# A change to a kernel

A Trainium2 kernel in Tile for eight cores. Each change is traced through the code before it is run; then its result is given, and at the end why.

## The inputs

From the reference program:

~~~python
D_MODEL = 1024
BATCH = 1
SEQ = 1024
DEPTH = 1
CHUNK = 64
Q_BLOCK = 128
PLE_DIM = 256
GDN_HEADS = 4
GDN_DK = 128
GDN_DV = 128
GDN_CONV = 4
MLA_HEADS = 4
MLA_NOPE = 128
MLA_ROPE = 64
MLA_V = 128
MLA_Q_LORA = 384
MLA_KV_LORA = 256
ROPE_THETA = 10000.0
D_FF = 2816
FFN_CONV = 3
ALPHA = (2.0 * DEPTH) ** 0.25
BETA = (8.0 * DEPTH) ** -0.25
NORM_EPS = 1e-6
GDN_QK = GDN_HEADS * GDN_DK
GDN_VW = GDN_HEADS * GDN_DV
D_IN = 2 * GDN_QK + 2 * GDN_VW + 2 * GDN_HEADS + MLA_Q_LORA + MLA_KV_LORA + MLA_ROPE
D_MIX = GDN_VW + MLA_HEADS * MLA_V
kernel_name = "hybrid_gdn_mla_convffn_deepnorm"
_drawn_inputs = setup_float32
def setup_float32(seed: int = 0) -> dict:
    key = jax.random.key(0)
    ks = jax.random.split(key, 24)
    f32 = jnp.float32
    L = DEPTH
    def nrm(k, shape, scale):
        return jax.random.normal(k, shape, f32) * scale
    dt = jnp.exp(jax.random.uniform(ks[5], (L, GDN_HEADS), f32, math.log(1e-3), math.log(1e-1)))
    return {
        "x": nrm(ks[0], (BATCH, SEQ, D_MODEL), 1.0),
        "p": nrm(ks[1], (L, BATCH, SEQ, PLE_DIM), 1.0),
        "w_in": nrm(ks[2], (L, D_MODEL, D_IN), D_MODEL ** -0.5),
        "gdn_conv_w": nrm(ks[3], (L, GDN_CONV, 2 * GDN_QK + GDN_VW), GDN_CONV ** -0.5),
        "gdn_a_log": jnp.log(jax.random.uniform(ks[4], (L, GDN_HEADS), f32, 1.0, 16.0)),
        "gdn_dt_bias": dt + jnp.log(-jnp.expm1(-dt)),
        "gdn_norm_g": 1.0 + nrm(ks[6], (L, GDN_DV), 0.02),
        "mla_q_norm_g": 1.0 + nrm(ks[7], (L, MLA_Q_LORA), 0.02),
        "mla_w_q_up": nrm(ks[8], (L, MLA_Q_LORA, MLA_HEADS * (MLA_NOPE + MLA_ROPE)), MLA_Q_LORA ** -0.5),
        "mla_kv_norm_g": 1.0 + nrm(ks[9], (L, MLA_KV_LORA), 0.02),
        "mla_w_kv_up": nrm(ks[10], (L, MLA_KV_LORA, MLA_HEADS * (MLA_NOPE + MLA_V)), MLA_KV_LORA ** -0.5),
        "w_out": nrm(ks[11], (L, D_MIX, D_MODEL), BETA * D_MIX ** -0.5),
        "ln1_g": 1.0 + nrm(ks[12], (L, D_MODEL), 0.02),
        "ln1_b": nrm(ks[13], (L, D_MODEL), 0.02),
        "ffn_w_up": nrm(ks[14], (L, D_MODEL, 2 * D_FF), D_MODEL ** -0.5),
        "ffn_conv_w": nrm(ks[15], (L, FFN_CONV, 2 * D_FF), FFN_CONV ** -0.5),
        "ffn_conv_b": nrm(ks[16], (L, 2 * D_FF), 0.01),
        "ffn_w_down": nrm(ks[17], (L, D_FF, D_MODEL), BETA * D_FF ** -0.5),
        "ple_w_gate": nrm(ks[18], (L, D_MODEL, D_MODEL), D_MODEL ** -0.5),
        "ple_b_gate": nrm(ks[19], (L, D_MODEL), 0.01),
        "ple_w_proj": nrm(ks[20], (L, PLE_DIM, D_MODEL), BETA * PLE_DIM ** -0.5),
        "ln2_g": 1.0 + nrm(ks[21], (L, D_MODEL), 0.02),
        "ln2_b": nrm(ks[22], (L, D_MODEL), 0.02),
    }
def setup_float32(seed=0):
    import zlib
    import numpy as np
    out = dict(_drawn_inputs(seed))
    spreads = {}
    factors = {'gdn_a_log': 2.87,
     'gdn_norm_g': 39.16,
     'mla_q_norm_g': 8.0,
     'mla_kv_norm_g': 8.0,
     'ln1_g': 2.844,
     'ln1_b': 2.722,
     'ffn_conv_b': 8.0,
     'ple_b_gate': 200.0,
     'ln2_g': 20.707,
     'ln2_b': 21.331}
    for name, (base, spread) in spreads.items():
        noise = np.random.default_rng([zlib.crc32(name.encode()), seed]).standard_normal(out[name].shape)
        drawn = base * np.exp(spread * noise) if base else spread * noise
        out[name] = __import__('jax').numpy.asarray(drawn.astype(out[name].dtype))
    for name, factor in factors.items():
        out[name] = (out[name] * factor).astype(out[name].dtype)
    return out
def setup_inputs():
    return {k: jnp.asarray(v).astype(jnp.bfloat16) for k, v in setup_float32(0).items()}
~~~

## The kernel

This version passes the check below. Parts that the changes do not touch are left out, as marked.

~~~python
import ml_dtypes
import numpy as np
import concourse.bass as bass
from concourse import mybir
F32 = mybir.dt.float32
BF = mybir.dt.bfloat16
ALU = mybir.AluOpType
ACT = mybir.ActivationFunctionType
AX = mybir.AxisListType
RG = [list(range(8))]
ALPHA = 2.0**0.25
EPS = 1e-6
# ... lines 13 to 15 left out
KB = 1024
# ... lines 17 to 20 left out
def _tables():
# ... lines 22 to 35 left out
    ropet = np.concatenate([cos, sin], 1).astype(np.float32)
    ct = np.concatenate([cos, cos], 1).T.reshape(64, 8, 128).transpose(1, 0, 2)
    st = np.concatenate([-sin, sin], 1).T.reshape(64, 8, 128).transpose(1, 0, 2)
# ... lines 39 to 53 left out
class _Region:
    def __init__(self, pool, base, end):
        self.pool, self.at, self.end = pool, base, end
    def tile(self, shape, dtype, name, bufs=1):
        n = 4 if dtype == F32 else 2
        for d in shape[1:]:
            n *= d
        n = (n + 31) // 32 * 32
        off = self.at
        self.at += n * bufs
        assert self.at <= self.end, (name, self.at, self.end)
        return self.pool.tile(shape, dtype, name=name, offset=off, bufs=bufs), off
def kernel(tc, ins, outs):
    nc = tc.nc
    V, S, G, T = nc.vector, nc.scalar, nc.gpsimd, nc.tensor
    ins = {k: v[tuple(slice(None) for _ in v.shape)] for k, v in ins.items()}
    I = {k: v[0] for k, v in ins.items()}
    pid = nc.sync.partition_id()
    constb_h, ropet_h, ropef_h, mk_h, ind_h, sel_h = [nc.inline_tensor(a, name=f"tbl{i}") for i, a in enumerate(_tables())]
    sync_dep = mybir.DependencyInfo(mybir.DependencyClass.Sync, mybir.DependencyReason.DATA)
# ... lines 74 to 76 left out
    def mm(out, l, r, start, stop, **kw):
        return T.matmul(out, l, r, start=start, stop=stop, **kw)
    def bc(ap, axis, n):
        a = ap.unsqueeze(axis)
        sh = list(a.shape)
        sh[axis] = n
        return a.to_broadcast(sh)
    nosync = mybir.DependencyInfo(mybir.DependencyClass.NoSync, mybir.DependencyReason.DATA)
# ... lines 85 to 94 stand in the diff
    with tc.sbuf_pool(name="sb", bufs=1) as pool, tc.psum_pool(name="psA", bufs=4) as psA, tc.psum_pool(
        name="psB", bufs=1
    ) as psB:
        def bankA():
            return psA.tile([128, 512], F32, name="bankA")
        def bankB():
            return psB.tile([128, 512], F32, name="bankB", bufs=4, offset=0)
        def tbankA():
            return psA.tile([128, 8, 128], BF, name="tbankA", tag="bankA")
        def tbankB():
            return psB.tile([128, 8, 128], BF, name="tbankB", tag="bankB", bufs=4, offset=0)
        oA, oB = 0, 13 * KB
        oC = oB + 32 * KB
        oD = oC + 16 * KB
        oE = oD + 44160
        top = 212800
        RA = _Region(pool, oA, oB)
        A = lambda shape, dt, name: RA.tile(shape, dt, name)[0]
        x_t = A([128, 1024], BF, "x_t")
        cb = A([128, 9, 128], BF, "cb")
        sel = A([128, 9], F32, "sel")
        colsE = A([128, 48], F32, "colsE")
        colsF = A([128, 22], F32, "colsF")
# ... lines 118 to 121 left out
        ones = A([128, 128], BF, "ones")
        eps_c = A([128, 1], F32, "eps_c")
        hl128 = A([128, 1], F32, "hl128")
        ident = cb[:, 0, :]
        Uinc = cb[:, 1, :]
        at = lambda shape, dt, name, off: pool.tile(shape, dt, name=name, offset=off)
        WUP = [128, 8, 2, 256]
        w_out = at([128, 8, 1024], BF, "w_out", oB)
        w_pg = at([128, 8, 1024], BF, "w_pg", oB + 16 * KB)
        wup, wdn = [None] * 11, [None] * 11
# ... lines 132 to 149 stand in the diff
            _Region(pool, eG1, eG2),
            _Region(pool, eG2, eM),
            _Region(pool, eM, eC),
            _Region(pool, eC, top),
        )
        G1 = lambda shape, dt, name, bufs=1: R1.tile(shape, dt, name, bufs)[0]
        G2 = lambda shape, dt, name, bufs=1: R2.tile(shape, dt, name, bufs)[0]
        M = lambda shape, dt, name, bufs=1: RM.tile(shape, dt, name, bufs)[0]
        C = lambda shape, dt, name, bufs=1: RC.tile(shape, dt, name, bufs)[0]
        Q4 = [128, 4, 128]
# ... lines 160 to 169 stand in the diff
            ld(tl[:, :, t0 : t0 + b - a], I["w_in"][:, a:b].rearrange("(k p) n -> p k n", p=128))
        rowsE = M([48, 128], BF, "rowsE")
        rowsF = M([22, 128], BF, "rowsF")
# ... lines 173 to 192 stand in the diff
        G.dma_start(out=rowsF[0:3, :], in_=ins["mla_q_norm_g"].rearrange("o (c f) -> (o c) f", f=128))
        G.dma_start(out=rowsF[3:5, :], in_=ins["mla_kv_norm_g"].rearrange("o (c f) -> (o c) f", f=128))
        G.dma_start(out=rowsF[5:6, :], in_=ins["gdn_norm_g"])
        G.dma_start(out=rowsF[6:14, :], in_=ins["ln1_g"].rearrange("o (c f) -> (o c) f", f=128))
        G.dma_start(out=rowsF[14:22, :], in_=ins["ln1_b"].rearrange("o (c f) -> (o c) f", f=128))
        w_qu = M([128, 3, 768], BF, "w_qu")
        w_kv = M([128, 2, 1024], BF, "w_kv")
        p_t = M([128, 256], BF, "p_t")
        w_pp, oPP = RM.tile([128, 2, 1024], BF, "w_pp")
        ropef = M([64, 2, 128], F32, "ropef")
        ld(w_qu[:], I["mla_w_q_up"].rearrange("(k p) n -> p k n", p=128))
        ld(w_kv[:], I["mla_w_kv_up"].rearrange("(k p) n -> p k n", p=128))
        nc.sync.dma_start(out=ropef[:], in_=ropef_h[bass.ds(pid * 64, 64), :].rearrange("p (a b) -> p a b", b=128))
# ... lines 206 to 222 stand in the diff
            warm = bankB()
            for _ in range(n):
                mm(warm[:, 0:128], ones[:], ones[:], True, True)
        warmup(24)
        tb = tbankA()
        for k in range(8):
            T.transpose(tb[:, k, :], x_t[:, k * 128 : (k + 1) * 128], ident)
# ... lines 230 to 248 left out
        f512 = lambda name: pool.tile([128, 512], F32, name=name, tag="f512", offset=oF, bufs=3)
        oF = eG1 + 25 * KB
        def proj(base, wt, bank, grp, st):
            if grp[0] == 0:
                st["ps"] = bank()
            elif grp[0] == 3:
                st["ps"] = bank()
            ps = st["ps"]
            for d in grp:
                n = d % 3
                for k in range(8):
                    mm(ps[:, n * 131 : (n + 1) * 131], wt[:, k, d * 128 : (d + 1) * 128], xT[:, k, :], k == 0, k == 7)
            if grp[-1] == 2:
                V.tensor_copy(pT[:, base : base + 3, :].rearrange("p a b -> p (a b)"), ps[:, 0:393])
            if grp[-1] == 3:
                S.copy(pT[:, base + 3, :], ps[:, 0:131])
        def conv(base, bank, grp, st):
            if grp[0] == 0:
                st["cv"] = bank()
            cv = st["cv"]
            for d in grp:
                for j in range(4):
                    mm(cv[:, d * 128 : (d + 1) * 128], diag[:, base + d, j, :], pT[:, base + d, j : j + 128], j == 0, j == 3)
        def silu_into(dst, src):
            e1, l1 = f512("e1"), f512("l1")
            S.activation(e1[:], src, ACT.Exp, scale=-1.0)
            S.activation(l1[:], e1[:], ACT.Ln, bias=1.0)
            S.activation(e1[:], l1[:], ACT.Exp, scale=-1.0)
# ... lines 277 to 307 stand in the diff
        gB = G1([128, 2, 4, 128], BF, "gB")
# ... lines 309 to 350 stand in the diff
            mm(ps_c[:, 4:8], ones[:], ghl[:, n, :], n == 0, n == 1)
        cc = G1([128, 8], F32, "cc")
# ... lines 353 to 417 stand in the diff
            pg3 = ps_g[p][:, 0:256].rearrange("p (a b) -> p a b", b=128)
            NN[p] = at([128, 2, 2, 128], BF, f"NN{p}", oNN + p * 1024)
            V.tensor_tensor(GT[:, hs_, :], pg3, Eq[:, hs_, :], ALU.mult)
            V.tensor_tensor(NN[p][:, 0], pg3, El8[:, hs_, :], ALU.mult)
            V.tensor_tensor(NN[p][:, 1], GT[:, hs_, :], bc(cb[:, 3, :], 1, 2), ALU.mult)
            for l in range(4):
                G.tensor_tensor(CT[l][:, hs_, :], GT[:, hs_, :], bc(cb[:, 5 + l, :], 1, 2), ALU.mult)
# ... lines 425 to 430 left out
        def apply(p, left, rt_):
            ps = bankA()
            mm(ps[:], ident, f4(left), True, False)
            for d in range(2):
                mm(rg(ps, 0, d), left[:, 1, d, :], rt_(d), False, False)
                mm(rg(ps, 1, d), rt_(d), left[:, 1, d, :], False, d == 1)
            nx = newXX(p)
            cp(p, f4(nx), ps[:])
            return nx
        rhsu = G2([128, 4, 256], BF, "rhsu")
        kdq = G2([128, 4, 256], BF, "kdq")
        vT = G2(Q4, BF, "vT")
        qT = G2(Q4, BF, "qT")
        base = G2([128, 4, 256], BF, "base")
# ... lines 445 to 447 left out
        def f_vconv():
            conv(8, bankB, (0, 1, 2, 3), sv)
            silu_into(flat(vT), sv["cv"][:])
        def f_tbk():
# ... lines 452 to 454 left out
            V.tensor_tensor(rhsu[:, :, 0:128], tbk[:, 0:4, :], bc(ex[:, 0:4], 2, 128), ALU.mult)
            V.tensor_tensor(kdq[:, :, 0:128], tbk[:, 0:4, :], bc(ex[:, 8:12], 2, 128), ALU.mult)
        def f_r0():
            ps_r0 = bankB()
            for h in range(4):
                o = ps_r0[:, h * 128 : (h + 1) * 128]
                mm(o, gB[:, 0, h, :], Uinc, True, False)
                mm(o, gB[:, 1, h, :], Uinc, False, True)
            S.activation(flat(egr), ps_r0[:], ACT.Exp)
            G.tensor_tensor(base[:, :, 0:128], bc(ident, 1, 4), bc(ex[:, 4:8], 2, 128), ALU.mult)
        def f_tbv():
            tbv = tbankB()
            for h in range(4):
                T.transpose(tbv[:, h, :], vT[:, h, :], ident)
            V.tensor_tensor(rhsu[:, :, 128:256], tbv[:, 0:4, :], bc(sb[:], 2, 128), ALU.mult)
        def f_qconv():
            conv(0, bankB, (0, 1, 2, 3), sq_)
            silu_into(flat(qT), sq_["cv"][:])
            V.tensor_tensor(base[:, :, 128:256], qT[:], egr[:], ALU.mult)
            G.tensor_tensor(qsq[:], qT[:], qT[:], ALU.mult)
        def f_qk():
# ... lines 476 to 479 left out
        def f_qn():
# ... lines 481 to 485 left out
        cqh, oCqh = RM.tile([128, 384], BF, "cqh")
        cqT = M([128, 3, 128], BF, "cqT")
        wqs = M([128, 3, 4, 64], BF, "wqs")
        wkT = at([128, 8, 128], BF, "wkT", oHalo)
        qn = A(Q4, BF, "qn")
        rr = [None, None]
# ... lines 492 to 501 stand in the diff
                G.tensor_copy(wqs[:, k, :, 32:64], wv[:, k, :, 128:160])
            tbq = tbankB()
            for k in range(3):
                T.transpose(tbq[:, k, :], cqh[:, k * 128 : (k + 1) * 128], ident)
            V.tensor_tensor(cqT[:], tbq[:, 0:3, :], bc(colsF[:, 0:3], 2, 128), ALU.mult)
        def f_wkT():
# ... lines 508 to 512 left out
        def f_qnope():
# ... lines 514 to 518 left out
        def f_qrope(i):
            ps = bankB()
            for h in range(4):
                for k in range(3):
                    l = w_qu[:, k, h * 192 + 128 : h * 192 + 192] if i == 0 else wqs[:, k, h, :]
                    mm(ps[0:64, h * 128 : (h + 1) * 128], l, cqT[:, k, :], k == 0, k == 2)
            rr[i] = f512(f"rr{i}")[0:64, :].rearrange("p (a b) -> p a b", b=128)
            V.tensor_tensor(rr[i], ps[0:64, :].rearrange("p (a b) -> p a b", b=128), bc(ropef[:, i, :], 1, 4), ALU.mult)
            if i == 1:
                G.tensor_tensor(qr[0:64], rr[0], rr[1], ALU.add)
        def f_qa(l):
            ps = bankB()
# ... lines 531 to 560 stand in the diff
                mm(rg(ps, 0, d), NN[p][:, 1, d, :], NN[p][:, 0, d, :], True, True)
# ... lines 562 to 568 stand in the diff
                mm(ps[:, d * 128 : (d + 1) * 128], W2[p][:, 1, d, :], W2[p][:, 0, d, :], True, True)
# ... lines 570 to 595 stand in the diff
                mm(ps[:, d * 256 : (d + 1) * 256], XX[p][:, 1, d, :], rhsu[:, 2 * p + d, :], True, True)
# ... lines 597 to 633 stand in the diff
        mx = M([128, 4, 4], F32, "mx")
        ol = at([128, 4, 2, 128], BF, "ol", oEgr)
        def scores(h):
            sc = psB.tile([128, 1024], F32, name=f"sc{h % 2}", offset=(h % 2) * 4096)
            for n in range(2):
                o = sc[:, n * 512 : (n + 1) * 512]
                for l in range(2):
                    mm(o, qa[:, l, h, :], KV[:, n * 4 : n * 4 + 4, 256 + l * 128 : 384 + l * 128], l == 0, False)
                mm(o, qr[:, h, :], KR[:, n * 512 : (n + 1) * 512], False, True)
            V.reduce_max(mx[:, h, 0:1], sc[:], AX.X)
            V.tensor_scalar(mx[:, h, 1:2], mx[:, h, 0:1], -SC, None, ALU.mult)
            P = PTP[:, 4096 + (h % 2) * 1024 : 5120 + (h % 2) * 1024]
            S.activation(P, sc[:], ACT.Exp, bias=mx[:, h, 1:2], scale=SC, accum_out=mx[:, h, 2:3])
            V.reciprocal(mx[:, h, 3:4], mx[:, h, 2:3])
            V.tensor_scalar(P, P, mx[:, h, 3:4], None, ALU.mult)
# ... lines 649 to 657 left out
        def olat(h):
            ps = bankA()
            for l in range(2):
                for r in range(8):
                    mm(ps[:, l * 128 : (l + 1) * 128], KV[:, r, l * 128 : (l + 1) * 128], PT[:, h, r, :], r == 0, r == 7)
            V.tensor_tensor(ol[:, h], ps[:, 0:256].rearrange("p (a b) -> p a b", b=128), bc(colsF[:, 3:5], 2, 128), ALU.mult)
        def wvup(h):
            ps = bankA()
# ... lines 666 to 695 stand in the diff
        for h in range(4):
            mm(ps_o[:, h * 128 : (h + 1) * 128], kdq[:, h, 128:256], uu[:, h, :], h == 0, False, skip_group_check=True)
        for h in range(4):
            mm(
                ps_o[:, h * 128 : (h + 1) * 128],
                CTt[:, h, :],
# ... lines 702 to 738 left out
        for n in range(2):
            ps = bankB()
            for k in range(2):
                mm(ps[:], ptT[:, k, :], w_pp[:, k, n * 512 : (n + 1) * 512], k == 0, k == 1)
            S.copy(pp[:, n * 512 : (n + 1) * 512], ps[:])
        tb = tbankB()
        for n in range(2):
# ... lines 746 to 755 stand in the diff
        y1, oY1 = RL.tile([128, 1024], F32, "y1")
        bs = L([128, 2, 6], F32, "bs")
        mv = L([128, 4], F32, "mv")
        for n in range(2):
            ps = bankA()
# ... lines 761 to 770 left out
        for n in range(2):
            sl = slice(n * 512, (n + 1) * 512)
            V.tensor_scalar(xh[:, sl], y1[:, sl], mv[:, 0:1], mv[:, 3:4], ALU.subtract, ALU.mult)
        hW = L([128, 8, 130], BF, "hW")
        tb = tbankA()
        for k in range(8):
            T.transpose(tb[:, k, :], xh[:, k * 128 : (k + 1) * 128], ident)
            if k % 2:
# ... lines 779 to 788 stand in the diff
        hs = L([128, 8, 2], BF, "hs")
        V.tensor_copy(hs[:], hW[:, :, 128:130])
        hr = L([128, 8, 16], BF, "hr")
        with tc.collective(replica_groups=RG, shared_outs=[hr[:]], sems=1) as c4:
            (r4,) = c4.sems
            c4.remote_dma_broadcast_einops(hr[:], hs[:].rearrange("p a b -> p (a b)"), remote_sem=r4, repeat="R p f -> S p R f")
            c4.wait_inc(r4, 16, acquire=[hr[:]])
# ... lines 796 to 818 left out
        RL.at = oSg + 768
# ... lines 820 to 860 left out
        with tc.collective(
            replica_groups=RG,
            shared_outs=[e[:] for e in (evs.append(at([128, 8, 512], BF, "every0", oD)) or evs.append(at([128, 8, 512], BF, "every1", oD + 8 * KB)) or evs)],
            sems=2,
        ) as c5:
            for n in range(2):
# ... lines 867 to 870 left out
                c5.remote_dma_broadcast_einops(evs[n][:], fin[:], remote_sem=c5.sems[n], repeat="R p f -> S p R f")
            for n in range(2):
                c5.wait_inc(c5.sems[n], 16, acquire=[evs[n][:]])
                nc.sync.dma_start(out=orow[:, :, n * 512 : (n + 1) * 512], in_=evs[n][:])
~~~

## The check

Each version is built for the chip and then run in the instruction-level simulator with its race detector on. The run must end, and the outputs must be finite and agree with the reference within bounds. A version can fail by a data race, a semaphore race, a deadlock, NaN or inf, wrong values, a read of memory that it has not written, or a refusal by the build. The simulator fills memory that was never written with NaN and refuses most reads of bytes that still belong to an earlier tile. Tile gives a tile its slot at its first write; tiles of one tag take their slots in the order in which the code first writes them, while other ready work may be reordered; a deadlock over slots is found when the kernel is built.

## Change 1, to the kernel above

~~~diff
--- before.py
+++ after.py
@@ -85,10 +85,14 @@
     def after(inst, prev):
         tc.add_manual_dep(inst.ins, prev.ins.name, nosync, reason="activation table order")
         return inst
+    def last_send():
+        return next(i.name for i in reversed(nc.cur_bb.bb.instructions) if type(i).__name__.startswith("InstRemoteDMABroadcast"))
     flat = lambda t: t[:].rearrange("p a b -> p (a b)")
     bulk = []
-    def ld(dst, src):
+    def ld(dst, src, behind=None):
         i = nc.sync.dma_start(out=dst, in_=src)
+        if behind is not None:
+            tc.add_manual_dep(i.ins, behind, sync_dep, reason="leave the queue to the exchange")
         if len(bulk) >= 3:
             tc.add_manual_dep(i.ins, bulk[-3], sync_dep, reason="keep the queue short ahead of the exchanges")
         bulk.append(i.ins.name)
@@ -132,18 +136,18 @@
         for j in range(2):
             wup[j] = at(WUP, BF, f"wup{j}", oC + j * 8 * KB)
         w_k = at([128, 8, 512], BF, "w_k", oD)
-        w_ab = at([128, 8, 712], BF, "w_ab", oD + 8192)
+        w_ab = at([128, 8, 704], BF, "w_ab", oD + 8192)
         w_v = at([128, 8, 512], BF, "w_v", oD + 19584)
         w_q = at([128, 8, 512], BF, "w_q", oD + 27776)
         w_z = at([128, 8, 512], BF, "w_z", oD + 35968)
-        def load_wup(j, off=None):
+        def load_wup(j, off=None, behind=None):
             if off is not None:
                 wup[j] = at(WUP, BF, f"wup{j}", off)
             for g in range(2):
                 c0 = g * 2816 + j * 256
-                ld(wup[j][:, :, g, :], I["ffn_w_up"][:, c0 : c0 + 256].rearrange("(k p) n -> p k n", p=128))
+                ld(wup[j][:, :, g, :], I["ffn_w_up"][:, c0 : c0 + 256].rearrange("(k p) n -> p k n", p=128), behind)
         def load_wdn(j):
-            wdn[j] = at([128, 2, 1024], BF, f"wdn{j}", oE + j * 4 * KB)
+            wdn[j] = at([128, 2, 1024], BF, f"wdn{j}", oE + (j + (j > 4)) * 4 * KB)
             ld(wdn[j][:], I["ffn_w_down"][j * 256 : (j + 1) * 256, :].rearrange("(k p) n -> p k n", p=128))
         eG1, eG2, eM, eC = oE, oE + 31 * KB, oE + 54 * KB, oE + 86 * KB
         R1, R2, RM, RC = (
@@ -160,10 +164,10 @@
         V.memset(ones[:], 1.0)
         V.memset(eps_c[:], EPS)
         V.memset(hl128[:], float(-0.5 * np.log(128.0)))
-        S.preload_act_table_set("silu_and_others")
+        i_set6a = S.preload_act_table_set("natural_log_exp_and_others")
         diag_, oDiag = RC.tile([128, 6144], BF, "diag")
         diag = diag_[:].rearrange("p (i j c) -> p i j c", j=4, c=128)
-        pT, oPT = RC.tile([128, 12, 131], BF, "pT")
+        pT = C([128, 12, 131], BF, "pT")
         xT = C([128, 8, 131], BF, "xT")
         halo, oHalo = RM.tile([3, 1024], BF, "halo")
         def load_win(tl, a, b, t0=0):
@@ -173,20 +177,22 @@
         rowsL = M([88, 2, 128], BF, "rowsL")
         ropet = M([128, 64], F32, "ropet")
         ad = M([128, 2, 4], BF, "ad")
+        w_b8 = M([128, 8, 8], BF, "w_b8")
         qr = M([66, 4, 128], BF, "qr")
         KR = M([66, 1024], BF, "KR")
         nc.sync.dma_start(out=x_t[:], in_=I["x"][bass.ds(pid * 128, 128), :])
         nc.sync.dma_start(out=cb[:, 0, :], in_=constb_h[:, 0:128])
+        nc.sync.dma_start(out=w_b8[:], in_=I["w_in"][:, 2048:2056].rearrange("(k p) n -> p k n", p=128))
         nc.sync.dma_start(out=rowsE[:], in_=I["gdn_conv_w"].rearrange("t (c f) -> (t c) f", f=128))
         nc.sync.dma_start(out=halo[:], in_=I["x"][bass.ds((pid * 128 + 1021) % 1024, 3), :])
         nc.sync.dma_start(out=sel[:], in_=sel_h[bass.ds(pid * 128, 128), :])
         load_win(w_k, 512, 1024)
-        load_win(w_ab, 2048, 2760)
         nc.sync.dma_start(out=cb[:, 1:9, :], in_=constb_h[:, 128:1152].rearrange("p (a b) -> p a b", b=128))
+        load_win(w_v, 1024, 1536)
+        load_win(w_ab, 2056, 2760)
         nc.sync.dma_start(out=ropet[:], in_=ropet_h[bass.ds(pid * 128, 128), :])
         nc.sync.dma_start(out=KR[64:66, :], in_=mk_h[bass.ds(pid * 2, 2), :])
         nc.sync.dma_start(out=qr[64:66, :, :], in_=ind_h[:, :, :])
-        load_win(w_v, 1024, 1536)
         load_win(w_q, 0, 512)
         G.dma_start(out=ad[:, 0, :], in_=ins["gdn_a_log"].to_broadcast([128, 4]))
         G.dma_start(out=ad[:, 1, :], in_=ins["gdn_dt_bias"].to_broadcast([128, 4]))
@@ -206,17 +212,16 @@
         load_win(w_z, 1536, 2048)
         nc.sync.dma_start(out=p_t[:], in_=I["p"][0])
         ld(w_pp[:], I["ple_w_proj"].rearrange("(k p) n -> p k n", p=128))
-        for h in range(2):
-            ld(w_out[:, 4 - 4 * h : 8 - 4 * h, :], I["w_out"][512 - 512 * h : 1024 - 512 * h, :].rearrange("(k p) n -> p k n", p=128))
+        def load_w_out(h, behind=None):
+            ld(w_out[:, 4 * h : 4 * h + 4, :], I["w_out"][512 * h : 512 * h + 512, :].rearrange("(k p) n -> p k n", p=128), behind)
+        def load_w_pg(h, behind=None):
+            ld(w_pg[:, 4 * h : 4 * h + 4, :], I["ple_w_gate"][512 * h : 512 * h + 512, :].rearrange("(k p) n -> p k n", p=128), behind)
+        load_w_out(0)
         cwr = I["ffn_conv_w"].rearrange("t (c f) -> (t c) f", f=128)
         nc.sync.dma_start(out=rowsL[:, 0, :], in_=cwr[0:88, :])
         nc.sync.dma_start(out=rowsL[0:44, 1, :], in_=cwr[88:132, :])
         nc.sync.dma_start(out=rowsL[44:88, 1, :], in_=ins["ffn_conv_b"].rearrange("o (c f) -> (o c) f", f=128))
         nc.sync.dma_start(out=bgate[:], in_=ins["ple_b_gate"])
-        for h in range(2):
-            ld(w_pg[:, 4 * h : 4 * h + 4, :], I["ple_w_gate"][512 * h : 512 * h + 512, :].rearrange("(k p) n -> p k n", p=128))
-        for j in range(2):
-            load_wup(j)
         manual = tc.manual_schedule(engines={mybir.EngineType.PE})
         manual.__enter__()
         def warmup(n):
@@ -277,31 +282,24 @@
             V.tensor_tensor(dst, src, e1[:], ALU.mult)
         kT = G1(Q4, BF, "kT")
         sk, sv, sq_ = {}, {}, {}
-        proj(4, w_k, bankA, (0, 1, 2), sk)
-        proj(4, w_k, bankA, (3,), sk)
-        conv(4, bankA, (0, 1, 2, 3), sk)
-        i_silu = S.activation(flat(kT), sk["cv"][:], ACT.Silu)
-        i_set6 = after(S.preload_act_table_set("natural_log_exp_and_others"), i_silu)
-        ps_abq = bankB()
+        ps_ab = bankB()
         for k in range(8):
-            mm(ps_abq[:, 0:392], xT[:, k, 3:131], w_ab[:, k, 0:392], k == 0, k == 7)
-        abq = M([128, 392], F32, "abq")
-        V.tensor_copy(abq[:, 0:8], ps_abq[:, 0:8])
+            mm(ps_ab[:, 0:8], xT[:, k, 3:131], w_b8[:, k, :], k == 0, k == 7)
         ab = G1([128, 8], F32, "ab")
-        V.tensor_tensor(ab[:, 0:4], abq[:, 0:4], ad[:, 1, :], ALU.add)
-        V.tensor_scalar(ab[:, 4:8], abq[:, 4:8], -1.0, None, ALU.mult)
+        V.tensor_tensor(ab[:, 0:4], ps_ab[:, 0:4], ad[:, 1, :], ALU.add)
+        V.tensor_scalar(ab[:, 4:8], ps_ab[:, 4:8], -1.0, None, ALU.mult)
         nab = G1([128, 8], F32, "nab")
         V.scalar_tensor_tensor(nab[:], ab[:], -1.0, ab[:], ALU.mult, ALU.min)
-        after(S.activation(nab[:], nab[:], ACT.Exp), i_set6)
+        after(S.activation(nab[:], nab[:], ACT.Exp), i_set6a)
         S.activation(nab[:], nab[:], ACT.Ln, bias=1.0)
         sp = G1([128, 8], F32, "sp")
         V.scalar_tensor_tensor(sp[:], ab[:], 0.0, nab[:], ALU.max, ALU.add)
         ea = G1([128, 4], F32, "ea")
-        after(S.activation(ea[:], ad[:, 0, :], ACT.Exp), i_set6)
+        i_ea = after(S.activation(ea[:], ad[:, 0, :], ACT.Exp), i_set6a)
         g = G1([128, 4], F32, "g")
         V.scalar_tensor_tensor(g[:], sp[:, 0:4], -1.0, ea[:], ALU.mult, ALU.mult)
         sb = G1([128, 4], F32, "sb")
-        S.activation(sb[:], sp[:, 4:8], ACT.Exp, scale=-0.5)
+        i_sb = S.activation(sb[:], sp[:, 4:8], ACT.Exp, scale=-0.5)
         ghl = G1([128, 2, 4], BF, "ghl")
         V.tensor_copy(ghl[:, 0, :], g[:])
         V.tensor_tensor(ghl[:, 1, :], g[:], ghl[:, 0, :], ALU.subtract)
@@ -309,42 +307,9 @@
         V.tensor_copy(gB[:].rearrange("p a b c -> p (a b) c"), bc(ghl[:].rearrange("p a b -> p (a b)"), 2, 128))
         sbB = G1(Q4, BF, "sbB")
         V.tensor_copy(sbB[:], bc(sb[:], 2, 128))
-        ps_kv = bankB()
-        for k in range(8):
-            mm(ps_kv[:, 0:320], xT[:, k, 3:131], w_ab[:, k, 392:712], k == 0, k == 7)
-        kvs = M([128, 640], BF, "kvs")
-        G.memset(kvs[:, 512:640], 0.0)
-        st = M([128, 8], F32, "st")
-        kvf = M([128, 320], F32, "kvf")
-        V.tensor_copy(kvf[:, 256:320], ps_kv[:, 256:320])
-        junk = M([128, 384], BF, "junk")
-        after(S.activation(junk[:, 0:256], ps_kv[:, 0:256], ACT.Square, accum_out=st[:, 0:1]), i_set6)
-        S.activation(st[:, 1:2], st[:, 0:1], ACT.Ln, scale=1.0 / 256, bias=eps_c[:])
-        S.activation(st[:, 2:3], st[:, 1:2], ACT.Exp, scale=-0.5)
-        V.tensor_scalar(kvs[:, 0:256], ps_kv[:, 0:256], st[:, 2:3], None, ALU.mult)
-        rt = M([128, 4, 32], F32, "rt")
-        kr = M([128, 64], BF, "kr")
-        cos_, sin_ = ropet[:, 0:32], ropet[:, 32:64]
-        G.tensor_tensor(rt[:, 0, :], kvf[:, 256:288], cos_, ALU.mult)
-        G.tensor_tensor(rt[:, 1, :], kvf[:, 288:320], sin_, ALU.mult)
-        G.tensor_tensor(rt[:, 2, :], kvf[:, 256:288], sin_, ALU.mult)
-        G.tensor_tensor(rt[:, 3, :], kvf[:, 288:320], cos_, ALU.mult)
-        G.tensor_tensor(kr[:, 0:32], rt[:, 0, :], rt[:, 1, :], ALU.subtract)
-        G.tensor_tensor(kr[:, 32:64], rt[:, 2, :], rt[:, 3, :], ALU.add)
-        S.copy(abq[:, 8:392], ps_abq[:, 8:392])
-        rF = tbankB()
-        T.transpose(rF[:, 0, 0:22], rowsF[:], cb[0:22, 0, 0:22])
-        V.tensor_copy(colsF[:], rF[:, 0, 0:22])
-        sq = G1(Q4, BF, "sq")
-        V.tensor_tensor(sq[:], kT[:], kT[:], ALU.mult)
-        ps_ss = bankA()
-        mm(ps_ss[:], ones[:], flat(sq), True, True)
-        lnr = f512("lnr")
-        S.activation(lnr[:], ps_ss[:], ACT.Ln, bias=eps_c[:])
-        rk = f512("rk")
-        S.activation(rk[:], lnr[:], ACT.Exp, scale=-0.5)
-        proj(8, w_v, bankB, (0, 1, 2), sv)
-        ps_c = bankA()
+        proj(4, w_k, bankA, (0, 1, 2), sk)
+        proj(4, w_k, bankA, (3,), sk)
+        ps_c = bankB()
         for n in range(2):
             mm(ps_c[:, 0:4], Uinc, ghl[:, n, :], n == 0, n == 1)
         for n in range(2):
@@ -353,65 +318,116 @@
         V.tensor_copy(cc[:], ps_c[:, 0:8])
         ngc = G1([128, 4], F32, "ngc")
         V.tensor_scalar(ngc[:], cc[:, 0:4], -1.0, None, ALU.mult)
-        ps_sb = bankA()
+        ps_sb = bankB()
         for h in range(4):
             mm(ps_sb[:, h * 128 : (h + 1) * 128], sbB[:, h, :], ident, True, True)
+        conv(4, bankA, (0, 1, 2, 3), sk)
+        i_set18 = after(after(S.preload_act_table_set("silu_and_others"), i_sb), i_ea)
+        i_silu = after(S.activation(flat(kT), sk["cv"][:], ACT.Silu), i_set18)
+        i_set6 = after(S.preload_act_table_set("natural_log_exp_and_others"), i_silu)
         ps_rq = bankA()
         for h in range(4):
             o = ps_rq[:, h * 128 : (h + 1) * 128]
             mm(o, gB[:, 0, h, :], Uinc, True, False)
             mm(o, gB[:, 1, h, :], Uinc, False, False)
             mm(o, ident, cb[:, 2, :], False, True)
+        sq = G1(Q4, BF, "sq")
+        V.tensor_tensor(sq[:], kT[:], kT[:], ALU.mult)
+        proj(8, w_v, bankB, (0,), sv)
+        ps_ss = bankA()
+        mm(ps_ss[:], ones[:], flat(sq), True, True)
+        lnr = f512("lnr")
+        after(S.activation(lnr[:], ps_ss[:], ACT.Ln, bias=eps_c[:]), i_set6)
+        rk = f512("rk")
+        S.activation(rk[:], lnr[:], ACT.Exp, scale=-0.5)
         ksb = f512("ksb")
         V.tensor_tensor(ksb[:], ps_sb[:], flat(kT), ALU.mult)
         kp = G2(Q4, BF, "kp")
         V.tensor_tensor(flat(kp), ksb[:], rk[:], ALU.mult)
         Eq = G2(Q4, BF, "Eq")
         for h in range(4):
-            S.activation(Eq[:, h, :], ps_rq[:, h * 128 : (h + 1) * 128], ACT.Exp, bias=ngc[:, h : h + 1])
+            after(S.activation(Eq[:, h, :], ps_rq[:, h * 128 : (h + 1) * 128], ACT.Exp, bias=ngc[:, h : h + 1]), i_set6)
         ex = G2([128, 12], F32, "ex")
         kdl = G1([128, 4], F32, "kdl")
         V.tensor_tensor(kdl[:], cc[:, 4:8], cc[:, 0:4], ALU.subtract)
-        S.activation(ex[:, 0:8], cc[:], ACT.Exp)
-        S.activation(ex[:, 8:12], kdl[:], ACT.Exp)
-        tbl = tbankB()
-        for l in range(2):
-            T.transpose(tbl[:, l, :], kvs[:, l * 128 : (l + 1) * 128], ident)
-        T.transpose(tbl[0:64, 2, :], kr[:], ident)
-        V.tensor_copy(kvs[:, 256:512], tbl[:, 0:2, :].rearrange("p a b -> p (a b)"))
-        V.tensor_copy(kvs[0:64, 512:640], tbl[0:64, 2, :])
-        KV = at([128, 8, 640], BF, "KV", oD + 8192)
-        with tc.collective(replica_groups=RG, shared_outs=[KV[:]], sems=1) as c1:
-            (r1,) = c1.sems
-            c1.remote_dma_broadcast_einops(KV[:], kvs[:], remote_sem=r1, repeat="R p f -> S p R f")
-            c1.wait_inc(r1, 16, acquire=[KV[:]])
-        P2 = [128, 2, 128]
-        proj(8, w_v, bankB, (3,), sv)
-        ps_g = [bankA(), bankA()]
-        for h in range(4):
-            mm(ps_g[h // 2][:, (h % 2) * 128 : (h % 2 + 1) * 128], kp[:, h, :], kp[:, h, :], True, True)
+        after(S.activation(ex[:, 0:8], cc[:], ACT.Exp), i_set6)
+        after(S.activation(ex[:, 8:12], kdl[:], ACT.Exp), i_set6)
+        proj(8, w_v, bankB, (1, 2), sv)
         tbe = tbankA()
         for h in range(4):
             T.transpose(tbe[:, h, :], Eq[:, h, :], ident)
         El8 = G1(Q4, BF, "El8")
         V.tensor_tensor(El8[:], tbe[:, 0:4, :], bc(cb[:, 4, :], 1, 4), ALU.mult)
+        proj(8, w_v, bankB, (3,), sv)
+        kvs = M([128, 640], BF, "kvs")
+        G.memset(kvs[:, 512:640], 0.0)
+        st = M([128, 8], F32, "st")
+        kvf = M([128, 320], F32, "kvf")
+        junk = M([128, 384], BF, "junk")
+        rt = M([128, 4, 32], F32, "rt")
+        kr = M([128, 64], BF, "kr")
+        abq = M([128, 384], F32, "abq")
+        KV = at([128, 8, 640], BF, "KV", oD + 8192)
+        def f_kv():
+            ps_kv = bankB()
+            for k in range(8):
+                mm(ps_kv[:, 0:320], xT[:, k, 3:131], w_ab[:, k, 384:704], k == 0, k == 7)
+            V.tensor_copy(kvf[:, 256:320], ps_kv[:, 256:320])
+            S.activation(junk[:, 0:256], ps_kv[:, 0:256], ACT.Square, accum_out=st[:, 0:1])
+            S.activation(st[:, 1:2], st[:, 0:1], ACT.Ln, scale=1.0 / 256, bias=eps_c[:])
+            S.activation(st[:, 2:3], st[:, 1:2], ACT.Exp, scale=-0.5)
+            V.tensor_scalar(kvs[:, 0:256], ps_kv[:, 0:256], st[:, 2:3], None, ALU.mult)
+            cos_, sin_ = ropet[:, 0:32], ropet[:, 32:64]
+            G.tensor_tensor(rt[:, 0, :], kvf[:, 256:288], cos_, ALU.mult)
+            G.tensor_tensor(rt[:, 1, :], kvf[:, 288:320], sin_, ALU.mult)
+            G.tensor_tensor(rt[:, 2, :], kvf[:, 256:288], sin_, ALU.mult)
+            G.tensor_tensor(rt[:, 3, :], kvf[:, 288:320], cos_, ALU.mult)
+            G.tensor_tensor(kr[:, 0:32], rt[:, 0, :], rt[:, 1, :], ALU.subtract)
+            G.tensor_tensor(kr[:, 32:64], rt[:, 2, :], rt[:, 3, :], ALU.add)
+        def f_cq():
+            ps_cq = bankB()
+            for k in range(8):
+                mm(ps_cq[:, 0:384], xT[:, k, 3:131], w_ab[:, k, 0:384], k == 0, k == 7)
+            S.copy(abq[:], ps_cq[:, 0:384])
+            rF = tbankB()
+            T.transpose(rF[:, 0, 0:22], rowsF[:], cb[0:22, 0, 0:22])
+            V.tensor_copy(colsF[:], rF[:, 0, 0:22])
+        def f_tbl():
+            tbl = tbankB()
+            for l in range(2):
+                T.transpose(tbl[:, l, :], kvs[:, l * 128 : (l + 1) * 128], ident)
+            T.transpose(tbl[0:64, 2, :], kr[:], ident)
+            V.tensor_copy(kvs[:, 256:512], tbl[:, 0:2, :].rearrange("p a b -> p (a b)"))
+            V.tensor_copy(kvs[0:64, 512:640], tbl[0:64, 2, :])
+            with tc.collective(replica_groups=RG, shared_outs=[KV[:]], sems=1) as c1:
+                (r1,) = c1.sems
+                c1.remote_dma_broadcast_einops(KV[:], kvs[:], remote_sem=r1, repeat="R p f -> S p R f")
+                c1.wait_inc(r1, 16, acquire=[KV[:]])
+        P2 = [128, 2, 128]
+        ps_g = [bankA(), bankA()]
+        for h in range(4):
+            mm(ps_g[h // 2][:, (h % 2) * 128 : (h % 2 + 1) * 128], kp[:, h, :], kp[:, h, :], True, True)
         GT = G1(Q4, BF, "GT")
         CT = [G1(Q4, BF, f"CT{l}") for l in range(4)]
         oXX = R1.at
-        R1.at += 2 * 3 * 1024
+        R1.at += 2 * 2 * 1024
         oY = R1.at
-        R1.at += 2 * 2 * 512
+        R1.at += 2 * 4 * 512
         oNN = R1.at
         R1.at += 2 * 2 * 1024 + 2 * 512
         assert R1.at <= oF, (R1.at - eG1)
         NN, W2, W4, XX = [None] * 2, [None] * 2, [None] * 2, [None] * 2
         def newXX(p):
-            return pool.tile([128, 2, 2, 128], BF, name=f"XX{p}", tag=f"XX{p}", offset=oXX + p * 3072, bufs=3)
+            return pool.tile([128, 2, 2, 128], BF, name=f"XX{p}", tag=f"XX{p}", offset=oXX + p * 2048, bufs=2)
         def cp(p, dst, src):
             if p == 0:
                 V.tensor_copy(dst, src)
             else:
                 S.copy(dst, src)
+        Y = [[at(P2, BF, f"Y{p}{l}", oY + (p * 4 + l) * 512) for l in range(4)] for p in range(2)]
+        for p in range(2):
+            for l in range(4):
+                G.memset(Y[p][l][:], 0.0)
         f4 = lambda t: t[:].rearrange("p k h f -> p (k h f)")
         for p in range(2):
             hs_ = slice(2 * p, 2 * p + 2)
@@ -492,10 +508,10 @@
         qa, oQA = RM.tile([128, 2, 4, 128], BF, "qa")
         mq = {}
         def f_cqT():
-            S.activation(junk[:, 0:384], abq[:, 8:392], ACT.Square, accum_out=st[:, 3:4])
+            S.activation(junk[:, 0:384], abq[:], ACT.Square, accum_out=st[:, 3:4])
             S.activation(st[:, 4:5], st[:, 3:4], ACT.Ln, scale=1.0 / 384, bias=eps_c[:])
             S.activation(st[:, 5:6], st[:, 4:5], ACT.Exp, scale=-0.5)
-            G.tensor_scalar(cqh[:], abq[:, 8:392], st[:, 5:6], None, ALU.mult)
+            G.tensor_scalar(cqh[:], abq[:], st[:, 5:6], None, ALU.mult)
             wv = w_qu[:].rearrange("p k (h f) -> p k h f", f=192)
             for k in range(3):
                 G.tensor_copy(wqs[:, k, :, 0:32], wv[:, k, :, 160:192])
@@ -531,30 +547,48 @@
             for h in range(4):
                 mm(ps[:, h * 128 : (h + 1) * 128], wkT[:, h * 2 + l, :], qn[:, h, :], True, True)
             V.tensor_scalar(qa[:, l].rearrange("p a b -> p (a b)"), ps[:], colsF[:, 3 + l : 4 + l], None, ALU.mult)
+        ps_zt = {}
+        def f_z(a, b):
+            if a == 0:
+                ps_zt["z"] = bankB()
+            for k in range(a, b):
+                mm(ps_zt["z"][:], xT[:, k, 3:131], w_z[:, k, :], k == 0, k == 7)
+            if b == 8:
+                silu_into(flat(gz), ps_zt["z"][:])
         fills = [
-            f_vconv,
-            f_tbk,
-            lambda: proj(0, w_q, bankB, (0,), sq_),
-            lambda: proj(0, w_q, bankB, (1,), sq_),
-            lambda: proj(0, w_q, bankB, (2,), sq_),
-            lambda: proj(0, w_q, bankB, (3,), sq_),
-            f_tbv,
-            f_r0,
-            f_qconv,
-            f_cqT,
-            f_wkT,
-            f_qk,
-            f_qnope,
-            f_qn,
-            lambda: f_qrope(0),
-            lambda: f_qrope(1),
-            lambda: f_qa(0),
-            lambda: f_qa(1),
+            (2048, f_vconv),
+            (2560, f_kv),
+            (3100, f_cq),
+            (512, f_tbk),
+            (384, f_tbl),
+            (512, f_tbv),
+            (1024, f_r0),
+            (1048, lambda: proj(0, w_q, bankB, (0,), sq_)),
+            (1048, lambda: proj(0, w_q, bankB, (1,), sq_)),
+            (1048, lambda: proj(0, w_q, bankB, (2,), sq_)),
+            (1048, lambda: proj(0, w_q, bankB, (3,), sq_)),
+            (384, f_cqT),
+            (2048, f_qconv),
+            (1024, f_wkT),
+            (1536, f_qnope),
+            (512, f_qk),
+            (1536, lambda: f_qrope(0)),
+            (1536, lambda: f_qrope(1)),
+            (16, f_qn),
+            (512, lambda: f_qa(0)),
+            (512, lambda: f_qa(1)),
+            (2048, lambda: f_z(0, 4)),
+            (2048, lambda: f_z(4, 8)),
         ]
-        def fill(n=1):
-            for _ in range(n):
-                if fills:
-                    fills.pop(0)()
+        owed = [0]
+        def fillt(cols):
+            owed[0] += cols
+            while fills and owed[0] >= fills[0][0] // 2:
+                c, fn = fills.pop(0)
+                owed[0] -= c
+                fn()
+            if not fills:
+                owed[0] = 0
         for p in range(2):
             ps = bankA()
             for d in range(2):
@@ -562,7 +596,7 @@
                 mm(rg(ps, 1, d), NN[p][:, 0, d, :], NN[p][:, 1, d, :], True, True)
             W2[p] = at([128, 2, 2, 128], BF, f"W2{p}", oNN + 2048 + p * 1024)
             cp(p, f4(W2[p]), ps[:])
-            fill()
+            fillt(700)
         for p in range(2):
             ps = bankA()
             for d in range(2):
@@ -570,26 +604,48 @@
             W4[p] = at(P2, BF, f"W4{p}", oNN + 4096 + p * 512)
             cp(p, flat(W4[p]), ps[:, 0:256])
             XX[p] = apply(p, XX[p], lambda d: W2[p][:, 0, d, :])
-        fill()
+        fillt(700)
         for p in range(2):
             XX[p] = apply(p, XX[p], lambda d: W4[p][:, d, :])
-        fill()
+        fillt(700)
+        def blocks(ap, n, odd):
+            v = ap.rearrange("p h (m e n) -> p h m e n", e=2, n=n)
+            return v[:, :, :, odd, :]
+        def blk1(ap, n, odd):
+            return ap.rearrange("p (m e n) -> p m e n", e=2, n=n)[:, :, odd, :]
         for l in range(4):
-            Y = [None, None]
+            n = 8 << l
+            pair = lambda t: t.rearrange("p (h m n) -> p h m n", h=2, n=n)
             for p in range(2):
                 ps = bankA()
                 for d in range(2):
-                    mm(ps[:, d * 128 : (d + 1) * 128], CT[l][:, 2 * p + d, :], XX[p][:, 0, d, :], True, True)
-                Y[p] = pool.tile(P2, BF, name=f"Y{p}", tag=f"Y{p}", offset=oY + p * 1024, bufs=2)
-                cp(p, flat(Y[p]), ps[:, 0:256])
-            fill()
+                    mm(ps[:, d * 64 : (d + 1) * 64], CT[l][:, 2 * p + d, :], blk1(XX[p][:, 0, d, :], n, 0), True, True)
+                cp(p, blocks(Y[p][l][:], n, 0), pair(ps[:, 0:128]))
+            fillt(500)
             for p in range(2):
-                XX[p] = apply(p, XX[p], lambda d: Y[p][:, d, :])
-            fill(2)
-        while len(fills) > 4:
-            fill()
+                ps = bankA()
+                for kind in ((0, 1) if l < 3 else (1,)):
+                    X = XX[p][:, kind]
+                    o = ps[:, kind * 128 : kind * 128 + 128]
+                    if p:
+                        mm(o, ident, blocks(X, n, kind), True, False)
+                    for d in range(2):
+                        if kind == 0:
+                            a, b = XX[p][:, 1, d, :], blk1(Y[p][l][:, d, :], n, 0)
+                        else:
+                            a, b = Y[p][l][:, d, :], blk1(XX[p][:, 1, d, :], n, 1)
+                        mm(o[:, d * 64 : (d + 1) * 64], a, b, p == 0, p == 0 or d == 1)
+                for kind in ((0, 1) if l < 3 else (1,)):
+                    X = blocks(XX[p][:, kind], n, kind)
+                    o = pair(ps[:, kind * 128 : kind * 128 + 128])
+                    if p == 0:
+                        V.tensor_tensor(X, o, X, ALU.add)
+                    else:
+                        S.copy(X, o)
+            fillt(900)
         wn = G2(Q4, BF, "wn")
         uu = G2(Q4, BF, "uu")
+        gz = G2(Q4, BF, "gz")
         for p in range(2):
             ps = bankA()
             for d in range(2):
@@ -597,37 +653,39 @@
             pv = ps[:].rearrange("p (a b) -> p a b", b=256)
             V.tensor_scalar(wn[:, p * 2 : p * 2 + 2, :], pv[:, :, 0:128], -1.0, None, ALU.mult)
             S.copy(uu[:, p * 2 : p * 2 + 2, :], pv[:, :, 128:256])
-        for j in range(6):
-            load_wdn(j)
-        fill(2)
-        snd = at([128, 8, 192], BF, "snd", oPT)
+        fillt(900)
+        snd = at([128, 8, 192], BF, "snd", oD)
         CTt = G2(Q4, BF, "CTt")
-        for hp in range(2):
-            ps = bankA()
-            for d in range(2):
-                h = hp * 2 + d
-                o = ps[:, d * 256 : (d + 1) * 256]
-                mm(o, ident, base[:, h, :], True, False)
-                mm(o, wn[:, h, :], kdq[:, h, :], False, True)
-            pv = ps[:].rearrange("p (a b) -> p a b", b=256)
-            for vh in range(2):
-                dst = snd[:, hp * 4 : hp * 4 + 4, :].rearrange("p (h v) f -> p h v f", v=2)[:, :, vh, 0:128]
-                if vh == 0:
-                    V.tensor_copy(dst, pv[:, :, 0:128])
-                else:
-                    S.copy(dst, pv[:, :, 0:128])
-            if hp == 0:
-                psb = bankA()
-                for h in range(4):
-                    mm(psb[:, h * 128 : (h + 1) * 128], kdq[:, h, 0:128], uu[:, h, :], True, True)
-                V.tensor_copy(snd[:, :, 128:192], psb[:].rearrange("p (a b) -> p a b", b=64))
-            S.copy(CTt[:, hp * 2 : hp * 2 + 2, :], pv[:, :, 128:256])
+        psa = bankA()
+        for h in range(4):
+            o = psa[:, h * 128 : (h + 1) * 128]
+            mm(o, ident, base[:, h, 0:128], True, False)
+            mm(o, wn[:, h, :], kdq[:, h, 0:128], False, True)
+        psb = bankA()
+        for h in range(4):
+            mm(psb[:, h * 128 : (h + 1) * 128], kdq[:, h, 0:128], uu[:, h, :], True, True)
+        sv_ = snd[:].rearrange("p (h v) f -> p h v f", v=2)
+        pa3 = psa[:].rearrange("p (a b) -> p a b", b=128)
+        V.tensor_copy(sv_[:, :, 0, 0:128], pa3)
+        S.copy(sv_[:, :, 1, 0:128], pa3)
+        V.tensor_copy(snd[:, :, 128:192], psb[:].rearrange("p (a b) -> p a b", b=64))
         AB = G2([128, 8, 192], BF, "AB")
         with tc.collective(replica_groups=RG, shared_outs=[AB[:]], sems=1) as c2:
             (r2,) = c2.sems
             c2.remote_dma_broadcast_einops(AB[:], snd[:], remote_sem=r2, rearrange="R p S f -> S p R f")
+            t2 = last_send()
             c2.wait_inc(r2, 16, acquire=[AB[:]])
-        fill(99)
+        load_w_out(1, t2)
+        load_w_pg(0, t2)
+        while fills:
+            c, fn = fills.pop(0)
+            fn()
+        psc = bankA()
+        for h in range(4):
+            o = psc[:, h * 128 : (h + 1) * 128]
+            mm(o, ident, base[:, h, 128:256], True, False)
+            mm(o, wn[:, h, :], kdq[:, h, 128:256], False, True)
+        S.copy(flat(CTt), psc[:])
         V.tensor_copy(KR[0:64, :].rearrange("p (r f) -> p r f", f=128), KV[0:64, :, 512:640])
         PTP = at([128, 6144], BF, "PTP", oDiag)
         PT = PTP[:, 0:4096].rearrange("p (b a c) -> p b a c", a=8, c=128)
@@ -666,30 +724,35 @@
             for l in range(2):
                 mm(ps[:, 0:128], w_kv[:, l, h * 256 + 128 : h * 256 + 256], ol[:, h, l, :], l == 0, l == 1)
             S.copy(catT[:, 4 + h, :], ps[:, 0:128])
-        scores(0)
-        scores(1)
         Sall = G2([128, 8, 64], BF, "Sall")
         G.memset(Sall[:, 0, :], 0.0)
         V.tensor_copy(Sall[:, 1, :], AB[:, 0, 128:192])
-        ps_z = bankA()
+        scores(0)
         for n in range(1, 7):
             ps = bankA()
             mm(ps[:, 0:64], AB[:, n, 0:128], Sall[:, n, :], True, True)
             V.tensor_tensor(Sall[:, n + 1, :], ps[:, 0:64], AB[:, n, 128:192], ALU.add)
-            for k in ((n - 1,) if n < 5 else (2 * n - 6, 2 * n - 5)):
-                mm(ps_z[:], xT[:, k, 3:131], w_z[:, k, :], k == 0, k == 7)
+            if n == 3:
+                scores(1)
         Sin = G2([128, 8, 64], BF, "Sin")
         with tc.collective(replica_groups=RG, shared_outs=[Sin[:]], sems=1) as c3:
             (r3,) = c3.sems
             c3.remote_dma_broadcast_einops(Sin[:], Sall[:], remote_sem=r3, rearrange="R p S f -> S p R f")
+            t3 = last_send()
             c3.wait_inc(r3, 16, acquire=[Sin[:]])
-        gz = G2(Q4, BF, "gz")
-        silu_into(flat(gz), ps_z[:])
+        load_w_pg(1, t3)
+        for j in range(2):
+            load_wup(j, None, t3)
+        lnbc = at([128, 2, 1024], BF, "lnbc", oE + 20 * KB)
+        for n, nm in ((0, "g"), (1, "b")):
+            nc.sync.dma_start(out=lnbc[:, n, :], in_=ins["ln1_" + nm].to_broadcast([128, 1024]))
+        for j in range(5):
+            load_wdn(j)
         for j, o in ((2, oD), (3, oD + 19584), (4, oD + 27776), (5, oD + 35968)):
             load_wup(j, o)
         trans(0)
+        scores(2)
         trans(1)
-        scores(2)
         scores(3)
         olat(0)
         ps_o = bankA()
@@ -746,10 +809,10 @@
             T.transpose(tb[:, n, 0:88], rowsL[:, n, :], cb[0:88, 0, 0:88])
         V.tensor_copy(colsL[:].rearrange("p (a b) -> p a b", b=88), tb[:, 0:2, 0:88])
         manual.__exit__(None, None, None)
-        RL = _Region(pool, oE + 44 * KB, eC)
+        RL = _Region(pool, oE + 48 * KB, eC)
         L = lambda shape, dt, name, bufs=1: RL.tile(shape, dt, name, bufs)[0]
         load_wup(6, oD + 8192)
-        for j in range(6, 11):
+        for j in range(5, 11):
             load_wdn(j)
         load_wup(7, eC)
         load_wup(8, eC + 8 * KB)
@@ -779,10 +842,8 @@
                 V.tensor_scalar(hW[:, k, 2:130], tb[:, k, :], colsF[:, 6 + k : 7 + k], colsF[:, 14 + k : 15 + k], ALU.mult, ALU.add)
             else:
                 S.activation(hW[:, k, 2:130], tb[:, k, :], ACT.Identity, scale=colsF[:, 6 + k : 7 + k], bias=colsF[:, 14 + k : 15 + k])
-        lnbc = L([128, 2, 1024], BF, "lnbc")
         lnbc2 = L([128, 2, 1024], BF, "lnbc2")
         for n, nm in ((0, "g"), (1, "b")):
-            nc.sync.dma_start(out=lnbc[:, n, :], in_=ins["ln1_" + nm].to_broadcast([128, 1024]))
             nc.sync.dma_start(out=lnbc2[:, n, :], in_=ins["ln2_" + nm].to_broadcast([128, 1024]))
         load_wup(9, oB)
         load_wup(10, oB + 8 * KB)
~~~

### Trace

1. Hunks in order.
   - `last_send`, and `ld(..., behind)`: sync edges on loads.
   - `w_ab` shrinks to 704 columns; `wdn[j]` skips a 4 KiB slot after j = 4.
   - The table preload and `pT` declaration change; `w_b8` [128,8,8] is new, and the loads are reordered.
   - `w_out` and `w_pg` become functions; `load_wup` 0 and 1 move later.
   - The `ab` projection moves ahead of `proj(4, ...)`; the kv, cq and tbl blocks become `f_kv`, `f_cq`, `f_tbl`; `ps_c` and `ps_sb` move to bankB.
   - `XX` drops to 2 buffers; the `Y` tiles become eight, preset to zero.
   - `fills` becomes a list of (cost, function), run by `fillt`; `f_z` joins it.
   - The doubling levels update `XX` in place by blocks; `snd` moves to `oD`; the base product is split into `psa` and `psc`.
   - Scan, `lnbc` and late loads move.

2. `w_ab` split. `w_b8` takes columns 2048:2056 and `w_ab` takes 2056:2760, which is 704 columns. `f_cq` reads 0:384 and `f_kv` reads 384:704, widths 384 and 320. Formerly the slices were 8:392 and 392:712, so the same columns are used. The bytes are 704·8·2 = 11264 within 19584 − 8192 = 11392. This closes.

3. `wdn` addresses. For j = 0..4 they are oE + 0..16 KiB, ending at 20 KiB. `lnbc` takes 20 to 24 KiB. For j = 5 the slot is 6, at 24 KiB; for j = 10 it is 11, at 44 KiB, ending at 48 KiB, where `RL` now begins. No two overlap.

4. `XX` and `Y` space. Formerly XX took 2·3·1024 = 6144 and Y took 2·2·512 = 2048, together 8192. Now 2·2·1024 = 4096 and 2·4·512 = 4096, also 8192. `oXX + p * 2048` with two 1024-byte buffers fits. `blocks(Y[p][l][:], n, 0)` writes half the columns, and the gpsimd memset covers the other half first. This closes.

5. In-place levels. For l = 0, n = 8, `blk1` gives 8 pairs of 8, hence 64 columns per head. Each kind fills 128 PSUM columns, and kind 1 starts at 128, so both fit in one bank. For p = 1 the identity matmul has start True over 128 columns, then the two 64-column products add to it with stop at d = 1. Kind 1's start comes after kind 0's group has ended, so clearing the bank's bits leaves kind 0's sum intact: the Trainium skill's PSUM page says that only bits are cleared, not data. For p = 0 each product stands alone and VectorE adds the SBUF copy, with one PSUM input. Legal.

6. Who writes what the filled-in work supplies, and when? Formerly `fill()` popped by count: 2 + 1 + 1 + 4·(1 + 2) = 16 functions before the product with `rhsu`. Now the rule is `while fills and owed[0] >= fills[0][0] // 2`. By hand:
   - The first loop calls `fillt(700)` twice: 700 < 1024, then 1400 ≥ 1024, so `f_vconv` runs and owed = −648.
   - After W4: 52. After the second apply: 752. The next threshold is 2560 // 2 = 1280.
   - l = 0: 1252, no; 2152, `f_kv` runs, owed = −408.
   - l = 1: 92, then 992, below 3100 // 2 = 1550.
   - l = 2: 1492, no; 2392, `f_cq` runs, owed = −708.
   - l = 3: −208; 692 ≥ 256, `f_tbk` runs, owed = 180. The next is `f_tbl` at 384 // 2 = 192, and 180 < 192, so the loop stops.
   
   Total check: 700·4 + 1400·4 = 8400, less 2048 + 2560 + 3100 + 512 = 8220, leaves 180.

7. Next in the code is `mm(ps[:, d * 256 : (d + 1) * 256], XX[p][:, 1, d, :], rhsu[:, 2 * p + d, :], True, True)`, over all 256 columns of `rhsu`. Columns 0:128 were written by `f_tbk`. Columns 128:256 are written by `V.tensor_tensor(rhsu[:, :, 128:256], tbv..., ...)` in `f_tbv`, which still sits behind `f_tbl` in the list. Does a call come between? `fillt(900)` stands at eight spaces, after the whole p loop, so none does. The old list had `f_tbv` seventh, inside 16 pops. The three left-out lines after `base` could only matter if they preset `rhsu`; no printed line does.

8. Can the scheduler pull `f_tbv`'s write ahead? Dependencies follow the order of the code, so the read precedes that write and the write becomes a later overwrite. PE is also under `tc.manual_schedule`. The read is of unwritten columns on every schedule.

9. After the loop `fillt(900)` gives 1080. `f_tbl` runs (696), `f_tbv` runs (184), and `f_r0` at 1024 // 2 = 512 does not. Then `mm(o, ident, base[:, h, 0:128], True, False)` reads `base`. Its writers in print are `f_r0` (0:128) and `f_qconv` (128:256), both still queued and drained only after `c2`. So `base`, a whole tile, is read before any printed write of it, a second case of the same kind.

10. Does `f_z` meet an undeclared `gz`? It is last in the list and runs in the final drain, after `gz = G2(...)`. `psc` comes after that drain, so `base[:, h, 128:256]` and `kdq[:, h, 128:256]` have had `f_qconv` and the rest of the list before them. Closed.

11. `snd` at `oD` overlays `w_k`, 3072 of its 8192 bytes. `w_k` was last read by `proj(4, ...)`, earlier in code order, so the write waits for that release. `load_wup(2, oD)` follows the `c3` block and is after `snd`'s send. No fault is found there.

12. Weighing. The queue runs out of credit before `f_tbv` and again before `f_r0`, fixed by arithmetic at build time. `rhsu[:, :, 128:256]` and then `base[:, :, 0:128]` are read with no earlier write. The bytes would be NaN fill if the run continued, or the read would be refused; the cause in either case is a read of unwritten memory. The forecast is a failure of that kind, with NaN as the alternative label.

Verdict before the run: it reads memory that it has not written, or goes out of bounds (chance of passing: 4 in 100).

### Result

The version read memory that it had not written, or went out of bounds.

~~~text
concourse.bass_interp.WorkerFailure: Worker process crashed during simulation: 1 (exit code 1), 2 (exit code 1), 3 (exit code 1), 4 (exit code 1), 5 (exit code 1), 6 (exit code 1), 7 (exit code 1), 8 (exit code 1)
Worker 1 raised RuntimeError: Attempt to read data for sbuf tensor rhsu_521 (id: 91) accessed memory that's partially uninitialized
(The other workers' errors are in this exception's `raised`, and on stderr.)
~~~

## Trying a fix

Steps 6 and 7 found it: worker 1's `rhsu_521` is `rhsu`, partly uninitialized because the credit stops at 180 with `f_tbv` queued. Step 9 gives the same slip for `base`. One drain through `f_r0` ahead of the `rhsu` product supplies both writers and keeps the pacing elsewhere.

~~~diff
--- before.py
+++ after.py
@@ -644,4 +644,8 @@
                         S.copy(X, o)
             fillt(900)
+        while len(fills) > 16:
+            c, fn = fills.pop(0)
+            owed[0] -= c
+            fn()
         wn = G2(Q4, BF, "wn")
         uu = G2(Q4, BF, "uu")
~~~

Of 23 entries, 16 follow `f_r0`, so the drain runs `f_tbl`, `f_tbv` and `f_r0`; the credit falls to -1740 and the later `fillt(900)` pops nothing. `rhsu`, `kdq` and `base` then have their needed halves before use. No tile is added. Code after the product has not been shown to run: the block exchange, the scan and the moved `lnbc` and `wdn` addresses could hide a second fault, though their lifetimes look closed. Chance of passing: 82 in 100.

The patched version passed the check.

The run confirms that the drain ahead of `wn` closes the read of `rhsu`, and no read of `base` fails; the patched version was not run on a chip. It is a cure. It gives up spacing: `f_tbl`, `f_tbv` and `f_r0` run back to back, though the first reader of what `f_r0` writes is `psa`. "keeps the pacing elsewhere" is too strong, since by step 9's count the later `fillt(900)` would have popped two entries and now pops none.

## Why change 1 failed

The rule that decides the case is that a plain matmul's read of operand columns not yet written, here those of `rhsu`, fails the run; it comes from the stated check and from the message. Before the change a fixed number of pops protected both reads: 16 came before the product, with `f_tbv` seventh and `f_r0` eighth in the old list. A chip would be harmed: the products would use whatever bytes those columns held, giving wrong values in `uu` and in what `snd` sends.

The trace in hindsight. The forecast was right. Step 7 decided it, on the balance reached in step 6. Step 6's total, where 1400 is the 500 and 900 of one level, and its balances recount correctly. The second fault, step 9's read of `base` before `f_r0`, was not reached by the failing run; the patched version does not have it, since its drain runs `f_r0` before `psa`, but no run showed that fault by itself. Step 7 mentions left-out lines, but the verdict rests on them only so far as they do not preset `rhsu`, which the message bears out.

To carry over. When work queued as closures changes from a fixed number of pops to a cost budget, sum the credits against the costs up to each consumer, and check that every closure writing its operand has been popped by then.
